# A change to a kernel

A Trainium2 kernel in Tile. Each change is traced through the code before it is run; then its result is given, and at the end why.

## The reference

~~~python
import jax, jax.numpy as jnp
from jax import lax
import numpy as np
D_MODEL = 1024
BATCH = 1
SEQ = 1024
DEPTH = 1
HGRN_EXPAND = 128
HGRN_WIDTH = D_MODEL
HGRN_HEADS = HGRN_WIDTH // HGRN_EXPAND
HGRN_HEAD_V = HGRN_WIDTH // HGRN_HEADS
HGRN_CHUNK = 16
POOL_WINDOWS = (2, 4, 8, 16)
POOL_GROUPS = len(POOL_WINDOWS)
POOL_WIDTH = D_MODEL
POOL_GROUP_DIM = POOL_WIDTH // POOL_GROUPS
D_FF = 4 * D_MODEL
IN_COLS = 4 * HGRN_WIDTH + POOL_WIDTH + 2 * D_MODEL
DEEPNORM_ALPHA = (2.0 * DEPTH) ** 0.25
DEEPNORM_BETA = (8.0 * DEPTH) ** -0.25
LN_EPS = 1e-5
RMS_EPS = 1e-6
kernel_name = "hgrn2_multiscale_pool_gated_hybrid_deepnorm"
def layer_norm(x, g, b):
    xf = x.astype(jnp.float32)
    mu = jnp.mean(xf, axis=-1, keepdims=True)
    var = jnp.mean(jnp.square(xf - mu), axis=-1, keepdims=True)
    y = (xf - mu) * lax.rsqrt(var + LN_EPS)
    return (y * g.astype(jnp.float32) + b.astype(jnp.float32)).astype(x.dtype)
def hgrn2_chunked(q, k, v, log_f):
    B, S, H, dk = q.shape
    dv = v.shape[-1]
    n = S // HGRN_CHUNK
    def to_chunks(t):
        return t.reshape(B, n, HGRN_CHUNK, H, t.shape[-1]).transpose(1, 0, 3, 2, 4)
    q, k, v, log_f = to_chunks(q), to_chunks(k), to_chunks(v), to_chunks(log_f)
    G = jnp.cumsum(log_f, axis=3)
    G_last = G[:, :, :, -1:, :]
    q_dec = q * jnp.exp(G)
    k_inv = k * jnp.exp(-G)
    k_to_end = k * jnp.exp(G_last - G)
    causal = jnp.tril(jnp.ones((HGRN_CHUNK, HGRN_CHUNK), dtype=bool))
    scores = jnp.einsum('nbhtd,nbhsd->nbhts', q_dec, k_inv)
    scores = jnp.where(causal, scores, 0.0)
    o_intra = jnp.einsum('nbhts,nbhsv->nbhtv', scores, v)
    def step(state, xs):
        q_c, k_c, v_c, decay_c = xs
        o_inter = jnp.einsum('bhtd,bhdv->bhtv', q_c, state)
        new_state = jnp.swapaxes(decay_c, -1, -2) * state + jnp.einsum('bhsd,bhsv->bhdv', k_c, v_c)
        return new_state, o_inter
    state0 = jnp.zeros((B, H, dk, dv), jnp.float32)
    _, o_inter = lax.scan(step, state0, (q_dec, k_to_end, v, jnp.exp(G_last)))
    o = o_intra + o_inter
    return o.transpose(1, 0, 3, 2, 4).reshape(B, S, H, dv)
def causal_multiscale_pool(v):
    B, S, _ = v.shape
    vg = v.reshape(B, S, POOL_GROUPS, POOL_GROUP_DIM).astype(jnp.float32)
    csum = jnp.cumsum(vg, axis=1)
    pos = jnp.arange(S)
    outs = []
    for g, w in enumerate(POOL_WINDOWS):
        c = csum[:, :, g]
        lagged = jnp.pad(c, ((0, 0), (w, 0), (0, 0)))[:, :S]
        count = jnp.minimum(pos + 1, w).astype(jnp.float32)[:, None]
        outs.append((c - lagged) / count - vg[:, :, g])
    return jnp.stack(outs, axis=2).astype(v.dtype)
def hybrid_mixer(x, w_in, lower_bound, hgrn_norm_g, w_a, w_pool, pool_scale, w_out):
    B, S, _ = x.shape
    proj = x @ w_in
    hw = HGRN_WIDTH
    splits = [hw, 2 * hw, 3 * hw, 4 * hw, 4 * hw + POOL_WIDTH, 4 * hw + POOL_WIDTH + D_MODEL]
    q, f_pre, i_val, o_gate, pool_v, gate_a, gate_b = jnp.split(proj, splits, axis=-1)
    qf = jax.nn.silu(q.astype(jnp.float32)) * (HGRN_EXPAND ** -0.5)
    lb = lower_bound.astype(jnp.float32)
    f = lb + (1.0 - lb) * jax.nn.sigmoid(f_pre.astype(jnp.float32))
    k = 1.0 - f
    log_f = jnp.log(f)
    shp = (B, S, HGRN_HEADS, HGRN_EXPAND)
    o = hgrn2_chunked(qf.reshape(shp), k.reshape(shp),
                      i_val.astype(jnp.float32).reshape(B, S, HGRN_HEADS, HGRN_HEAD_V), log_f.reshape(shp))
    o = o * lax.rsqrt(jnp.mean(jnp.square(o), axis=-1, keepdims=True) + RMS_EPS)
    o = o.reshape(B, S, hw) * hgrn_norm_g.astype(jnp.float32) * jax.nn.sigmoid(o_gate.astype(jnp.float32))
    a = o.astype(x.dtype) @ w_a
    pooled = causal_multiscale_pool(pool_v)
    b = jnp.einsum('bsgc,gcd->bsgd', pooled, w_pool).reshape(B, S, POOL_WIDTH) * pool_scale
    merged = jax.nn.sigmoid(gate_a) * a + jax.nn.sigmoid(gate_b) * b
    return merged @ w_out
def sq_relu_mlp(x, w_up, w_down):
    return jnp.square(jax.nn.relu(x @ w_up)) @ w_down
def setup_inputs(seed: int = 0) -> dict:
    key = jax.random.key(seed)
    ks = jax.random.split(key, 15)
    f32 = jnp.float32
    nrm = lambda k, s: jax.random.normal(k, s, f32)
    return {
        "x": nrm(ks[0], (BATCH, SEQ, D_MODEL)),
        "w_in": nrm(ks[1], (DEPTH, D_MODEL, IN_COLS)) * D_MODEL ** -0.5,
        "lb_logits": nrm(ks[2], (DEPTH + 1, HGRN_WIDTH)) * 0.5,
        "hgrn_norm_g": 1.0 + 0.05 * nrm(ks[3], (DEPTH, HGRN_WIDTH)),
        "w_a": nrm(ks[4], (DEPTH, HGRN_WIDTH, D_MODEL)) * HGRN_WIDTH ** -0.5,
        "w_pool": nrm(ks[5], (DEPTH, POOL_GROUPS, POOL_GROUP_DIM, POOL_GROUP_DIM)) * POOL_GROUP_DIM ** -0.5,
        "pool_scale": 1.0 + 0.05 * nrm(ks[6], (DEPTH, POOL_WIDTH)),
        "w_out": nrm(ks[7], (DEPTH, D_MODEL, D_MODEL)) * (D_MODEL ** -0.5) * DEEPNORM_BETA,
        "ln1_g": 1.0 + 0.05 * nrm(ks[8], (DEPTH, D_MODEL)),
        "ln1_b": 0.02 * nrm(ks[9], (DEPTH, D_MODEL)),
        "w_up": nrm(ks[10], (DEPTH, D_MODEL, D_FF)) * D_MODEL ** -0.5,
        "w_down": nrm(ks[11], (DEPTH, D_FF, D_MODEL)) * (D_FF ** -0.5) * DEEPNORM_BETA,
        "ln2_g": 1.0 + 0.05 * nrm(ks[12], (DEPTH, D_MODEL)),
        "ln2_b": 0.02 * nrm(ks[13], (DEPTH, D_MODEL)),
    }
def reference(x, w_in, lb_logits, hgrn_norm_g, w_a, w_pool, pool_scale, w_out,
              ln1_g, ln1_b, w_up, w_down, ln2_g, ln2_b):
    lower_bounds = jnp.cumsum(jax.nn.softmax(lb_logits.astype(jnp.float32), axis=0), axis=0)
    for l in range(DEPTH):
        mix = hybrid_mixer(x, w_in[l], lower_bounds[l], hgrn_norm_g[l], w_a[l], w_pool[l],
                           pool_scale[l], w_out[l])
        x = layer_norm(DEEPNORM_ALPHA * x + mix, ln1_g[l], ln1_b[l])
        x = layer_norm(DEEPNORM_ALPHA * x + sq_relu_mlp(x, w_up[l], w_down[l]), ln2_g[l], ln2_b[l])
    return x
_drawn_inputs = setup_inputs
def setup_inputs(seed=0):
    import zlib
    import numpy as np
    out = dict(_drawn_inputs(seed))
    spreads = {}
    factors = {'lb_logits': 6.24, 'hgrn_norm_g': 8.0, 'pool_scale': 4.593, 'ln1_b': 2.727, 'ln2_b': 2.755}
    for name, (base, spread) in spreads.items():
        noise = np.random.default_rng([zlib.crc32(name.encode()), seed]).standard_normal(out[name].shape)
        drawn = base * np.exp(spread * noise) if base else spread * noise
        out[name] = __import__('jax').numpy.asarray(drawn.astype(out[name].dtype))
    for name, factor in factors.items():
        out[name] = (out[name] * factor).astype(out[name].dtype)
    return out
~~~

## The kernel

This version passes the check below. Parts that the changes do not touch are left out, as marked.

~~~python
import math
from contextlib import ExitStack, contextmanager, nullcontext
import concourse.bass as bass
import concourse.tile as tile
from concourse import mybir
from concourse.masks import make_identity
from concourse._compat import with_exitstack
F32 = mybir.dt.float32
F32R = mybir.dt.float32r
U32 = mybir.dt.uint32
AF = mybir.ActivationFunctionType
ALU = mybir.AluOpType
_TC = dict(schedule_with_timeline_sim=True)
P = 128
S = 1024
D = 1024
FF = 4096
KT = D // P
HEADS = 8
HALF = 512
CH = HALF // P
SUB = 16
NB = HALF // SUB
# ... lines 24 to 30 stand in the diff
IDLE_PRODUCTS = 12
WINDOWS = (2, 4, 8, 16)
ALPHA = 2.0 ** 0.25
LN_EPS = 1e-5
RMS_EPS = 1e-6
QSCALE = float(P) ** -0.5
PSUM = bass.MemoryType.PSUM
@with_exitstack
def tile_hybrid_block(
    ctx: ExitStack,
    tc: tile.TileContext,
# ... lines 42 to 56 left out
):
    nc = tc.nc
    V, A, G, PE = nc.vector, nc.scalar, nc.gpsimd, nc.tensor
# ... lines 60 to 63 left out
    const = ctx.enter_context(tc.tile_pool(name="const", bufs=1))
# ... lines 65 to 67 left out
    pad = ctx.enter_context(tc.tile_pool(name="pad", bufs=1, side="right"))
    G.memset(pad.tile([P, 24], F32, name="pad_top"), 0.0)
# ... lines 70 to 72 left out
    def nm(s):
        seq[0] += 1
        return f"{s}_{seq[0]}"
    def act_tile():
        return act.tile([P, 2, HALF], F32R, tag="act", name=nm("act"))
    hg_tags = ["hg", "sc"]
    def ps_tile(tag="pj", bufs=4):
        if tag == "hg":
            hg_tags.append(hg_tags.pop(0))
            tag, bufs = hg_tags[-1], 1
        return pp.tile([P, HALF], F32, tag=tag, name=nm("ps_" + tag), bufs=bufs)
    def f(t):
        return t.bitcast(F32)
    def mm3(ps, terms):
        n = len(terms)
        for i, (wh, wl, xh, xl) in enumerate(terms):
            PE.matmul(ps, wh, xh, start=i == 0, stop=False)
            PE.matmul(ps, wh, xl, start=False, stop=False)
            PE.matmul(ps, wl, xh, start=False, stop=i == n - 1)
    def split_act(src):
        t = act_tile()
        hi, lo = t[:, 0], t[:, 1]
        A.copy(hi, src)
        V.tensor_sub(lo, src, f(hi))
        return hi, lo
    def split(src, tile_of):
        hi, lo = tile_of(), tile_of()
        A.copy(hi, src)
        V.tensor_sub(lo, src, f(hi))
        return hi, lo
    def split_into(t, src):
        hi = A.copy(t[:, 0], src)
        return V.tensor_sub(t[:, 1], src, f(t[:, 0])), hi
    ident = const.tile([P, P], F32, name="ident")
    make_identity(nc, ident)
    cmask = const.tile([P, P], F32, name="cmask")
    G.memset(cmask, 1.0)
    G.affine_select(
        out=cmask, in_=cmask, compare_op=ALU.is_ge, fill=0.0, base=0,
        pattern=[[1, P]], channel_multiplier=-1,
    )
    eps_rms = const.tile([P, 1], F32, name="eps_rms")
    G.memset(eps_rms, RMS_EPS)
    eps_ln = const.tile([P, 1], F32, name="eps_ln")
    G.memset(eps_ln, LN_EPS)
    inv_n = const.tile([P, HALO], F32, name="inv_n")
    for i in range(HALO):
        G.memset(inv_n[:, i : i + 1], 1.0 / (i + 1))
# ... lines 121 to 136 left out
    def first_tokens(name, *tags):
        for kp in range(CH):
            ps, _ = transposed(r[:CH], HALF if name == "a12" else 0, kp, tags[kp % len(tags)])
# ... lines 140 to 169 left out
    def w_blocks(src, c1, c2, tile_of=raw_tile):
        raw = tile_of(), tile_of()
        def load(*which):
            for kh in range(2):
                rows_of = src[kh * HALF : (kh + 1) * HALF, :].rearrange("(k p) c -> p k c", p=P)
                if c2 == c1 + P and len(which) == 2:
                    done = nc.sync.dma_start(
                        out=raw[kh].rearrange("p k n c -> p k (n c)"), in_=rows_of[:, :, c1 : c1 + 2 * P]
                    )
                else:
                    for n in which:
                        c = (c1, c2)[n]
                        done = nc.sync.dma_start(out=raw[kh][:, :, n], in_=rows_of[:, :, c : c + P])
            return done
        return raw, load
    def loaded_blocks(*args):
        raw, load = w_blocks(*args)
        load(0, 1)
        return raw
    def w_tile():
        return wq.tile([P, CH, P], F32R, tag="w", name=nm("w"), bufs=NW)
    def w_part(src):
        return split(src, w_tile)
    def w_diff(a, b):
        t = wq.tile([P, CH, P], F32, tag="t", name=nm("t"), bufs=2)
# ... lines 195 to 197 left out
    def c_wide(short=None):
        n_c[0] += short is None
        pool, n = (wq, 2) if (n_c[0] % 3 == 0 if short is None else short) else (ca, 4)
        return pool.tile([P, HALF + 2 * HALO], F32, tag="c", name=nm("c"), bufs=n)[:, : HALO + HALF]
    spare = []
    def c_tile(short=None):
        return spare.pop() if spare else c_wide(short)[:, HALO:]
    def c_soon():
        return c_tile(True)
    def c_late():
        return c_tile(False)
    def pair(raw, rooms, takes, pz_tag="pj", twin=False, pc_tag="pj"):
        b11, b12, b21, b22 = raw if len(raw) == 4 else (raw[kh][:, :, n] for kh in range(2) for n in range(2))
        c, ps = {}, {}
        def copied(room, ps):
            t = room()
            A.copy(t, ps)
# ... lines 215 to 234 left out
        def p1(w):
            ps["a"] = ps_tile()
            prod(ps["a"], w, "a11", True)
            c[11] = copied(rooms[0], ps["a"])
        def p2(w):
            ps["c"] = ps_tile(pc_tag, 4 if pc_tag == "pj" else 2)
            prod(ps["c"], w, "a12", True)
        def p7(w):
            ps["z"] = ps_tile(pz_tag, 4 if pz_tag == "pj" else 2)
            prod(ps["z"], w, "s3", True)
            with tc.high_priority(PRIO):
                takes[0](added(c[11], ps["c"]))
                c[22] = copied(rooms[2], ps["z"])
        def p6(w):
            prod(ps["a"], w, "s2", False)
            with tc.high_priority(PRIO):
# ... lines 251 to 253 left out
        def p4(w):
            prod(ps["z"], w, "a22", False)
            if not twin:
                with tc.high_priority(PRIO):
                    takes[2](added(c[21], ps["z"]))
        def p5(w):
            prod(ps["a"], w, "s1", False)
            with tc.high_priority(PRIO):
                takes[3](added(c[22], ps["a"]))
        def p3(w):
            prod(ps["a"], w, "s4", False)
            with tc.high_priority(PRIO):
# ... lines 266 to 268 left out
        def b_21():
            return w_part(b21)
        def b_22():
            return w_part(b22)
        return (
            ((t0,), ((t0, p1),)),
            ((b_21,), ((b_21, p2),)),
            *(
                (((t3,), ((t3, p7),)), ((t4,), ((t4, p4),)), ((t2,), ((t2, p6),)), ((t1,), ((t1, p5),)))
                if twin
                else (((t3, t2), ((t2, p6), (t3, p7))), ((t1, t4), ((t1, p5), (t4, p4))))
# ... lines 280 to 285 stand in the diff
            if made_now:
                made_now.pop(0)()
            with tc.issue_after(made_last[behind[i]]) if behind and behind[i] else nullcontext():
                ws = [{operand: operand() for operand in operands} for operands, _ in steps]
            for n in range(len(ws[0])):
                if made_now:
                    made_now.pop(0)()
# ... lines 293 to 298 stand in the diff
                with tc.issue_after(made_last[after]) if after else nullcontext():
                    second_tokens(name, tag)
            return made
        made = (
            (lambda: None, later("a22", "tr")), (later("s2", after="s3"),), (later("s1", after="s2"),),
            (later("s4", after="s1"),), (),
        )
        behind = (None, "s3", None, None, None)
        run(*(p[2 : 3] for p in pairs), made=made, behind=behind)
        run(third[:1])
        run(*(p[3 : 5] for p in pairs), made=made[1:], behind=behind[1:])
# ... lines 310 to 315 left out
    vd = [[dram(f"v{u}_{nh}", CH * HALF) for nh in range(2)] for u in range(2)]
    ca = ctx.enter_context(tc.tile_pool(name="ca", bufs=4, reuse_waits="tile"))
    wq = w_scope.enter_context(tc.tile_pool(name="wq", bufs=1, side="right", reuse_waits="tile"))
    with tc.tile_pool(name="xr", bufs=8, side="right", reuse_waits="tile") as xr:
# ... lines 320 to 324 left out
        ps = ps_tile("hg", 2)
        for _ in range(IDLE_PRODUCTS):
            PE.matmul(ps[:, P : 2 * P], ident, ident, start=True, stop=True)
        PE.transpose(ps[:, 0:32], prm_r, ident[0:32, 0:32])
        V.tensor_copy(prm, ps[:, 0:32])
        g_col, pscale = prm[:, 16:24], prm[:, 24:32]
# ... lines 331 to 336 left out
        A.activation(e01, e01, AF.Exp)
        V.tensor_add(lb, e01[:, 0:8], e01[:, 8:16])
        V.reciprocal(lb, lb)
        V.tensor_mul(lb, lb, e01[:, 0:8])
        V.tensor_scalar(one_lb, lb, -1.0, 1.0, ALU.mult, ALU.add)
# ... lines 342 to 351 left out
        def act_rows():
            return [f(act_tile()) for _ in range(2)]
        def wide_rows():
            return [xr.tile([P, CH, HALF], F32, tag="b", name=nm("b"), bufs=1)]
        def raw_tile_rows():
            return [raw_tile().rearrange("p k n c -> p (k n c)").rearrange("p (k c) -> p k c", c=HALF) for _ in range(2)]
# ... lines 358 to 366 left out
        for k0, k1 in ((0, 1), (1, 2), (2, 4)):
            load_x(0, slice(k0 * P, k1 * P))
            load_block(b11, 0, 0, (k0, k1))
        load_x(0, slice(HALF, D))
        load_block(b21, 1, 0)
        load_x(1, slice(0, HALF))
        load_block(b22, 1, 1)
        load_block(b12, 0, 1)
        load_x(1, slice(HALF, D))
# ... lines 376 to 378 left out
        def three(ps, w, name, k, c, first):
            t = slice(c * P, (c + 1) * P)
            th, tl = xp[name][k][:, 0, t], xp[name][k][:, 1, t]
            PE.matmul(ps, th, w[k][0], start=first, stop=False, skip_group_check=True)
            PE.matmul(ps, th, w[k][1], start=False, stop=False, skip_group_check=True)
            PE.matmul(ps, tl, w[k][0], start=False, stop=k == CH - 1, skip_group_check=True)
        chain = [ps_tile() for _ in range(CH)]
        def onto_chain(w, name, first, take):
            for k in range(CH):
                for c in range(CH):
                    three(chain[c], w, name, k, c, first and k == 0)
            with tc.high_priority(PRIO):
# ... lines 391 to 394 left out
                ps = ps_tile("hg", 2)
# ... lines 396 to 403 left out
        def copied(rooms, room):
            def take(c, ps):
                rooms[c] = room()
                A.copy(rooms[c], ps)
# ... lines 408 to 414 left out
        def take_p6(c, ps):
            made_last["p6"] = taken["s2", c] = V.tensor_add(c21[c], c21[c], ps).ins
# ... lines 417 to 420 left out
        def take_p3(c, ps):
            t = c_soon()
            A.copy(t, ps)
            put(0, 1, c, t)
        first_tokens("a11", "tr", "tr", "hg", "hg")
        w = parts(b11)
        first_tokens("a12", "tr")
# ... lines 428 to 430 left out
        second_tokens("s3", "tr")
# ... lines 432 to 436 left out
        second_tokens("a22", "tr")
        c22_rooms = iter(r[CH:])
        by_rows(w, "s3", copied(c22, lambda: next(c22_rooms)[:, :HALF]))
# ... lines 440 to 465 left out
    od = [[dram(f"o{h}_{u}") for u in range(2)] for h in range(HEADS)]
    ogd = [[dram(f"og{h}_{u}") for u in range(2)] for h in range(HEADS)]
    gad = [[dram(f"ga{j}_{u}") for u in range(2)] for j in range(8)]
    gbd = [[dram(f"gb{j}_{u}") for u in range(2)] for j in range(8)]
    pod = [[dram(f"po{j}_{u}") for u in range(2)] for j in range(8)]
    pbd = [[dram(f"pb{j}_{u}") for u in range(2)] for j in range(8)]
    osd = {name: [dram(f"{name}_{kp}") for kp in range(CH)] for name in ("s1", "s2", "s3", "s4")}
    merged = [[None] * KT for _ in range(2)]
# ... lines 474 to 478 left out
    def loaded(src, tile_of):
        t = tile_of()
        nc.sync.dma_start(out=t, in_=src)
        return t
    def o_operand(name):
        where = dict(a11=lambda kp: od[kp][0], a12=lambda kp: od[kp + CH][0], a22=lambda kp: od[kp + CH][1])
        for kp in range(CH):
            src = where[name](kp) if name in where else osd[name][kp]
            xp[name][kp] = act_tile()
            split_into(xp[name][kp], loaded(src, c_tile))
    def o_sums(kp, tile_of=c_tile):
        a11, a21, a12, a22 = (loaded(od[k][u], tile_of) for k, u in ((kp, 0), (kp, 1), (kp + CH, 0), (kp + CH, 1)))
        V.tensor_add(a22, a21, a22)
        V.tensor_sub(a21, a11, a21)
        V.tensor_sub(a11, a22, a11)
        V.tensor_sub(a12, a12, a11)
        for name, t in zip(("s3", "s2", "s1", "s4"), (a21, a11, a22, a12)):
            nc.sync.dma_start(out=osd[name][kp], in_=t)
    hg_scope = ExitStack()
    hgp = hg_scope.enter_context(tc.tile_pool(name="hgp", bufs=1, reuse_waits="tile"))
    mg_scope = ExitStack()
    with tc.tile_pool(name="tmp", bufs=1, side="right", reuse_waits="tile") as tmp:
# ... lines 501 to 513 stand in the diff
        def small(tag, shape, bufs=2):
            n = math.prod(shape[1:])
# ... lines 516 to 522 stand in the diff
            def take_f(u):
                def take(src):
                    t = fs[u] = fs[u] or tt("f")
                    A.activation(t, src, AF.Sigmoid)
                    A.activation(t, t, AF.Identity, bias=lb[:, h : h + 1], scale=one_lb[:, h : h + 1])
                return take
            def take_q(u):
                def take(src):
                    t = qs[u] = tt("q")
                    A.activation(t, src, AF.Sigmoid)
                    V.scalar_tensor_tensor(t, src, QSCALE, t, ALU.mult, ALU.mult)
                return take
            run(pair(
# ... lines 536 to 542 stand in the diff
        def output_gates(h):
            def take(dst, src=False):
                def put(t):
                    s = c_late() if src else t
                    A.activation(s, t, AF.Sigmoid)
                    nc.sync.dma_start(out=dst, in_=s)
                return put
            run(pair(
                loaded_blocks(w_in, 3 * D + h * P, 3 * D + (h + 1) * P), (c_soon, c_late, c_late),
                (take(ogd[h][0]), take(ogd[h + 1][0], True), take(ogd[h][1]), take(ogd[h + 1][1])),
            ))
        def gates(j):
            spare = j == KT - 1
            rooms = [lambda tag=tag: tt(tag) for tag in ("q", "f", "og")] if spare else (c_soon, c_late, c_late)
            def take(dst, src=None, more=None):
                def put(t):
                    s = (tt("v") if spare else c_late()) if src else t
                    more_of = loaded(more, lambda: tt("v")) if more is not None else None
                    A.activation(s, t, AF.Sigmoid)
                    if more_of is not None:
                        V.tensor_mul(s, s, more_of)
                    nc.sync.dma_start(out=dst if more is None else more, in_=s)
# ... lines 565 to 570 left out
        def pool_products(g):
            tags = iter(("q", "f", "og", "v") * 3)
            def room(dtype=F32):
                return tt(next(tags), dtype)
# ... lines 575 to 577 left out
            for u in range(2):
                pl = [split(loaded(pod[2 * g + i][u], room), row_tile) for i in range(2)]
                for i in range(2):
                    w = slice(i * P, (i + 1) * P)
                    j = 2 * g + i
                    t = room() if j == KT - 1 else loaded(gbd[j][u], room)
                    ps = ps_tile()
                    mm3(ps, [(wh[:, c, w], wl[:, c, w], *pl[c]) for c in range(2)])
                    if j == KT - 1:
                        A.activation(t, ps, AF.Copy, scale=pscale[:, j : j + 1])
                    else:
                        V.scalar_tensor_tensor(t, ps, pscale[:, j : j + 1], t, ALU.mult, ALU.mult)
                    nc.sync.dma_start(out=pbd[j][u], in_=t)
        def pooled(g):
            j, win = 2 * g, WINDOWS[g]
            def mean(c, u):
                for lo in (QUARTER, 0):
                    pv = c[:, lo : lo + HALO + QUARTER]
                    cur = pv
                    for lev in range(g + 1):
                        s = 1 << lev
                        nx = small("pA" if lev % 2 == 0 else "pC", [P, HALO + QUARTER + HALO], 1)[:, : HALO + QUARTER]
                        V.tensor_add(nx[:, 2 * s - 1 :], cur[:, 2 * s - 1 :], cur[:, s - 1 : HALO + QUARTER - s])
                        cur = nx
                    n = HALO
                    if u == 0 and lo == 0:
# ... lines 604 to 606 left out
                    V.scalar_tensor_tensor(pv[:, n:], cur[:, n:], 1.0 / win, pv[:, n:], ALU.mult, ALU.subtract)
# ... lines 608 to 610 left out
            before = small("bef", [P, HALO])
# ... lines 612 to 614 left out
            def first(c, i):
                G.memset(c[:, :HALO], 0.0)
# ... lines 617 to 621 left out
            def take_11(_):
                c = wide[0][0]
                A.copy(before, c[:, HALF:])
                first(c, 0)
            def take_21(_):
                c = wide[0][1]
                A.copy(c[:, :HALO], before)
                second(c, 0)
            def take_12(ps):
                c, c22 = c_wide(True), wide[1][1]
                A.copy(c[:, HALO:], ps)
                A.copy(c22[:, :HALO], c[:, HALF:])
                first(c, 1)
                second(c22, 1)
            run(pair(
                loaded_blocks(w_in, 4 * D + j * P, 4 * D + (j + 1) * P),
                (lambda: room(0, 0), lambda: room(0, 1), lambda: room(1, 1)), (take_11, take_12, take_21, lambda _: None),
            ))
        def blk(t):
            return t.rearrange("p (b s) -> p b s", s=SUB)
        def pairs_of(t):
            return t.rearrange("p (b e s) -> p b e s", e=2, s=SUB)
        def half64(t, e):
# ... lines 645 to 795 stand in the diff
        def mg_tile(tag, bufs):
            return lambda: (pk[0] if tag == "ga" else mg).tile([P, HALF], F32, tag=tag, name=nm(tag), bufs=bufs)
        pk, parked, wo = [], {}, []
        def out_row(raw, tile_of):
            hi, lo = tile_of()
            A.copy(hi, raw)
            V.tensor_sub(lo, raw, f(hi))
            wo.append((hi, lo))
        def parts_of(tile_of):
            def two():
                t = tile_of()
                return t[:, 0], t[:, 1]
            return two
        def gated(j, u, park):
            def take(src):
                t = loaded(gad[j][u], mg_tile("ga", 12))
                V.tensor_mul(t, t, src)
                V.tensor_add(t, t, loaded(pbd[j][u], mg_tile("gb", 2)))
# ... lines 814 to 818 left out
        def mg_raw():
            return mg.tile([P, CH, 2, P], F32, tag="raw", name=nm("raw"), bufs=3)
        def a_pair(p):
# ... lines 822 to 824 left out
            return pair(raw, (c_tile, room, room), takes, "hg", True)
# ... lines 826 to 828 left out
        def out_rows_of(*ks):
            for k in ks:
                out_row(loaded(w_out[k * P : (k + 1) * P, :HALF], mg_tile("gb", 2)), parts_of(act_tile))
# ... lines 832 to 840 left out
    with tc.tile_pool(name="pk", bufs=1, side="right", reuse_waits="tile") as parking:
# ... lines 842 to 849 left out
        for i, after in enumerate(then):
# ... lines 851 to 855 left out
    def stats(t, cc, st):
        V.bn_stats(st[:, cc], t[:, cc * HALF : (cc + 1) * HALF])
    def layer_norm(t, st, gamma, beta, fast=0):
        mv = stat.tile([P, 4], F32, tag="lmv", name=nm("lmv"), bufs=4)
        mean, rstd = mv[:, 0:1], mv[:, 2:3]
        V.bn_aggr(mv[:, 0:2], st)
        A.activation(rstd, mv[:, 1:2], AF.Sqrt, bias=eps_ln)
        if fast:
            parts = [slice(i, i + D // fast) for i in range(0, D, D // fast)]
            for w in parts:
                V.scalar_tensor_tensor(t[:, w], t[:, w], mean, gamma[:, w], ALU.subtract, ALU.mult)
            V.reciprocal(rstd, rstd)
            for w in parts:
                V.scalar_tensor_tensor(t[:, w], t[:, w], rstd, beta[:, w], ALU.mult, ALU.add)
            return
        V.reciprocal(rstd, rstd)
        V.tensor_scalar(mv[:, 3:4], mean, rstd, -1.0, ALU.mult, ALU.mult)
        A.activation(t, t, AF.Identity, bias=mv[:, 3:4], scale=rstd)
        V.tensor_mul(t, t, gamma)
        G.tensor_add(t, t, beta)
    def stat_tile():
        return stat.tile([P, 2, 6], F32, tag="lst", name=nm("lst"), bufs=8)
    def ln_params(tile_of, *srcs):
        out = []
        for src in srcs:
            out.append(tile_of())
            nc.scalar.dma_start(out=out[-1], in_=src.to_broadcast([P, D]))
        return out
    NP = FF // P // 2
    hid = [[hd.tile([P, HALF], F32, tag=f"h{i}_{s}", name=f"h{i}_{s}") for s in range(7)] for i in range(NP)]
    xd = [hd.tile([P, D], F32, tag=f"x{t}", name=f"x{t}") for t in range(8)]
    xt[0] = [c_tile() for _ in range(CH)]
    with tc.tile_pool(name="wo", bufs=1, side="right", reuse_waits="tile") as mp:
# ... lines 889 to 925 left out
    def down_rows(b, out):
        rows_of = w_down[b * M * 2 * P : (b + 1) * M * 2 * P, :].rearrange("(n s p) c -> s p n c", s=2, p=P)
        def load(s, n, behind):
            with tc.issue_after(behind.ins):
                nc.sync.dma_start(out=out[s][:, n : n + 2], in_=rows_of[s][:, n : n + 2])
        return [lambda behind, s=s, n=n: load(s, n, behind) for s in range(2) for n in range(0, M, 2)]
    with tc.tile_pool(name="up", bufs=1, side="right", reuse_waits="tile") as up:
# ... lines 933 to 943 left out
        def units(i, raw):
# ... lines 945 to 951 left out
            def last(src):
# ... lines 953 to 968 left out
            return pair(raw, (c_tile,) * 3, (take(0), last, take(2), take(3)), "hg", i < 2, "tr" if i == 2 else "pj")
# ... lines 970 to 972 left out
        for _, load in blocks:
# ... lines 974 to 994 left out
        for i in range(3, NP):
            raw, load = up_blocks(i)
# ... lines 997 to 1008 left out
        def turn(ring):
# ... lines 1010 to 1029 left out
        NBLK = NP // M
        banks = [[ps_tile() for _ in range(CH)], [ps_tile(tag, 2) for tag in ("hg", "hg", "tr", "tr")]]
# ... lines 1032 to 1096 left out
    for b in range(NBLK):
        if b:
            ws = ws_nxt
        last = b == NBLK - 1
# ... lines 1101 to 1126 left out
        _, _, chain, fresh, (_, nh) = ends[i]
# ... lines 1128 to 1140 left out
def kernel(**inputs):
# ... lines 1142 to 1148 left out
    for name in _INS:
        a = _np.ascontiguousarray(inputs[name])
        arrays[f"in_{name}_dram"] = a
        args.append(nc.dram_tensor(f"in_{name}_dram", a.shape, _mybir.dt.from_np(a.dtype), kind="ExternalInput").ap())
    for i, (shape, dtype) in enumerate(_OUTS):
        dt = _mybir.dt.from_np(_np.dtype(dtype))
        args.append(nc.dram_tensor(f"out_{i}_dram", shape, dt, kind="ExternalOutput").ap())
# ... lines 1156 to 1160 left out
~~~

## The check

Each version is built for the chip and then run in the instruction-level simulator with its race detector on. The run must end, and the outputs must be finite and agree with the reference within bounds. A version can fail by a data race, a semaphore race, a deadlock, NaN or inf, wrong values, a read of memory that it has not written, or a refusal by the build. The simulator fills memory that was never written with NaN and refuses most reads of bytes that still belong to an earlier tile. Tile gives a tile its slot at its first write; tiles of one tag take their slots in the order in which the code first writes them, while other ready work may be reordered; a deadlock over slots is found when the kernel is built. The race detector takes semaphore waits and drains, with what follows from them, as order. Queue order serves between TensorE's matmuls and transposes, except in the row-tile case below; on another engine it does not order a compute instruction's write after an earlier compute instruction's read, whatever the distance. It also counts as data races, when nothing orders them, two engines on one PSUM bank and 32-partition quadrant, reads included; two matmuls from different row tiles of one tiling mode into one bank and quadrant; and two Pool instructions in which different Q7 cores both read or both write the same 16 partitions, the cores being counted from each operand's start partition. A wait on an engine's compute instruction covers its earlier compute instructions. Most reads of SBUF or PSUM bytes last written under another tensor's name are refused, padding included.

## Change 1, to the kernel above

~~~diff
--- before.py
+++ after.py
@@ -24,7 +24,14 @@
 HALO = 16
 LINE = 16
 NW = 10
-PRIO_LAST = 3000
+PER_HALF = 8.9
+TURN_BACK = 4
+TURNS_AHEAD = 3
+ORDER = (
+    ("inputs", 1), ("pooled", 0), ("gates", 0), ("inputs", 2), ("output_gates", 2), ("inputs", 3), ("pooled", 1),
+    ("gates", 1), ("inputs", 4), ("output_gates", 4), ("inputs", 5), ("pooled", 2), ("gates", 2), ("inputs", 6),
+    ("output_gates", 6), ("pooled", 3), ("inputs", 7), ("gates", 3), ("gates", 4), ("gates", 5), ("gates", 6),
+)
 PRIO_WHOLE = 6000
 QUARTER = HALF // 2
 PRIO = 60
@@ -280,6 +287,7 @@
             ),
             ((b_22,), ((b_22, p3),)),
         )
+    turning = [iter(())]
     def run(*pairs, made=(), behind=()):
         for i, steps in enumerate(zip(*pairs)):
             made_now = list(made[i]) if made else []
@@ -293,6 +301,7 @@
                 for w, (_, products) in zip(ws, steps):
                     operand, product = products[n]
                     product(w[operand])
+                    next(turning[0], None)
     def run_second(pairs, third):
         def later(name, tag=None, after=None):
             def made():
@@ -501,13 +510,13 @@
         starts = hgp.tile([P, NB // 2, SUB], F32, name="starts")
         G.memset(starts, 0.0)
         G.memset(starts[:, :, 0:1], 1.0)
-        att = [hgp.tile([P, CH, P], F32, name=f"att{i}") for i in range(1)]
-        for t in att:
-            G.memset(t, 0.0)
+        att = hgp.tile([P, CH, P], F32, name="att")
+        G.memset(att, 0.0)
         hg_tags.remove("sc")
         sc = pp.tile([P, HALF], F32, tag="sc", name="sc", bufs=1)
         V.memset(sc, 0.0)
-        RINGS = dict(q=3, f=3, og=2, v=2, tA=2, tC=2, st=2)
+        first_of = starts.rearrange("p b s -> p (b s)")
+        RINGS = dict(q=3, f=3, og=2, v=2, tA=2, tH=2, st=2)
         def tt(tag, dtype=F32):
             pool = tmp if tag in ("q", "f", "og", "v") else hgp
             return pool.tile([P, HALF], dtype, tag=tag, name=nm(tag), bufs=RINGS.get(tag, 1))
@@ -516,7 +525,7 @@
             t = hgp.tile([P, max(n, LINE)], F32, tag=tag, name=nm(tag), bufs=bufs)[:, :n]
             return t if len(shape) == 2 else t.rearrange("p (a b) -> p a b", b=shape[2])
         def head_inputs(h, behind=()):
-            fs, qs = [None, None], [None, None]
+            fs, qs = inputs[h] = [None, None], [None, None]
             def room_f():
                 fs[1] = tt("f")
                 return fs[1]
@@ -536,7 +545,6 @@
                 loaded_blocks(w_in, h * P, D + h * P), (c_soon, c_late, room_f),
                 (take_q(0), take_f(0), take_q(1), take_f(1)),
             ), behind=behind)
-            return fs, qs
         def values(h, u):
             src = vd[u][h // CH].rearrange("p (c d) -> p c d", d=HALF)[:, :, h % CH * P : (h % CH + 1) * P]
             return loaded(src, lambda: tmp.tile([P, CH, P], F32, tag="v", name=nm("v"), bufs=RINGS["v"]))
@@ -645,151 +653,205 @@
             return t.rearrange("p (c e b s) -> p c e b s", e=2, b=2, s=2 * SUB)[:, :, e]
         def bc(a, shape):
             return a.unsqueeze(len(a.shape)).to_broadcast(shape)
-        def hgrn(h, u, ft, q, v, og, state):
-            fd = tt("tA")
-            for i in range(2):
-                w = slice(i * QUARTER, (i + 1) * QUARTER)
-                V.tensor_tensor_scan(fd[:, w], starts.rearrange("p b s -> p (b s)"), ft[:, w], 1.0, ALU.max, ALU.mult)
-            k = ft
-            A.activation(k, ft, AF.Identity, bias=cmask[:, P - 1 : P], scale=-1.0)
-            r = tt("tC")
-            for i in range(CH):
-                w = slice(i * P, (i + 1) * P)
-                V.reciprocal(r[:, w], fd[:, w])
-            T = small("T", [P, NB])
-            G.tensor_copy(T, blk(fd)[:, :, SUB - 1])
-            T2 = T.rearrange("p (b e) -> p b e", e=2)
-            p32 = small("p32", [P, CH, 4])
-            p32f = p32.rearrange("p c b -> p (c b)")
-            G.tensor_mul(p32f, T2[:, :, 0], T2[:, :, 1])
-            p64 = small("p64", [P, CH, 2])
-            p32p = p32f.rearrange("p (b e) -> p b e", e=2)
-            G.tensor_mul(p64.rearrange("p c e -> p (c e)"), p32p[:, :, 0], p32p[:, :, 1])
-            dec = small("dec", [P, CH])
-            G.tensor_mul(dec, p64[:, :, 0], p64[:, :, 1])
-            eq = small("eq", [P, CH, 4])
-            G.memset(eq[:, :, 0:1], 1.0)
-            G.tensor_copy(eq[:, :, 1], p32[:, :, 0])
-            G.tensor_copy(eq[:, :, 2], p64[:, :, 0])
-            G.tensor_mul(eq[:, :, 3], p64[:, :, 0], p32[:, :, 2])
-            ek = small("ek", [P, CH, 4])
-            G.memset(ek[:, :, 3:4], 1.0)
-            G.tensor_copy(ek[:, :, 2], p32[:, :, 3])
-            G.tensor_copy(ek[:, :, 1], p64[:, :, 1])
-            G.tensor_mul(ek[:, :, 0], p64[:, :, 1], p32[:, :, 1])
-            V.tensor_mul(q, q, fd)
-            kc = tt("tD")
-            V.tensor_mul(kc, k, r)
-            kr = tt("tE")
-            V.tensor_mul(blk(kr), blk(kc), bc(T, [P, NB, SUB]))
-            A.copy(pairs_of(kc)[:, :, 0], pairs_of(kr)[:, :, 0])
-            qc = tt("tF")
-            A.copy(pairs_of(qc)[:, :, 1], pairs_of(q)[:, :, 1])
-            V.tensor_mul(
-                pairs_of(qc)[:, :, 0], pairs_of(q)[:, :, 0],
-                bc(pairs_of(r)[:, :, 0, SUB - 1], [P, NB // 2, SUB]),
-            )
-            V.tensor_mul(pairs_of(q)[:, :, 1], pairs_of(q)[:, :, 1], bc(T2[:, :, 0], [P, NB // 2, SUB]))
-            V.tensor_mul(pairs_of(kr)[:, :, 0], pairs_of(kr)[:, :, 0], bc(T2[:, :, 1], [P, NB // 2, SUB]))
-            q64 = hgp.tile([P, CH, 2, 32], F32, tag="q64", name=nm("q64"))
-            k64 = hgp.tile([P, CH, 2, 32], F32, tag="k64", name=nm("k64"))
-            A.copy(q64[:, :, 0], half64(q, 1)[:, :, 0])
-            V.tensor_mul(q64[:, :, 1], half64(q, 1)[:, :, 1], bc(p32[:, :, 2], [P, CH, 32]))
-            A.copy(k64[:, :, 1], half64(kr, 0)[:, :, 1])
-            V.tensor_mul(k64[:, :, 0], half64(kr, 0)[:, :, 0], bc(p32[:, :, 1], [P, CH, 32]))
-            qi = tt("tA")
-            b32 = lambda t: t.rearrange("p (b s) -> p b s", s=32)
-            V.tensor_mul(b32(qi), b32(q), bc(eq.rearrange("p c b -> p (c b)"), [P, 16, 32]))
-            ke = tt("tC")
-            V.tensor_mul(b32(ke), b32(kr), bc(ek.rearrange("p c b -> p (c b)"), [P, 16, 32]))
-            pt = ps_tile("tr", 2)
-            for c in range(CH - u):
-                PE.transpose(pt[:, c * P : (c + 1) * P], ke[:, c * P : (c + 1) * P], ident)
-            ket = tt("tH")
-            A.copy(ket[:, : (CH - u) * P], pt[:, : (CH - u) * P])
-            ds = ps_tile("hg", 2)
-            for c in range(CH - u):
-                PE.matmul(ds[:, c * P : (c + 1) * P], ket[:, c * P : (c + 1) * P], v[:, c], start=True, stop=True)
-            st = tt("st")
-            for c in range(CH - u):
-                o = st[:, c * P : (c + 1) * P]
-                if state is None and c == 0:
-                    V.tensor_copy(o, ds[:, 0:P])
+        def chunk(c):
+            return slice(c * P, (c + 1) * P)
+        def b32(t):
+            return t.rearrange("p (b s) -> p b s", s=32)
+        class Half:
+            def __init__(self, h, u, before):
+                self.h, self.u, self.before = h, u, before
+            def prepare(self):
+                h, u = self.h, self.u
+                ft, q = inputs[h][0][u], inputs[h][1][u]
+                fd = tt("tA")
+                for i in range(2):
+                    w = slice(i * QUARTER, (i + 1) * QUARTER)
+                    V.tensor_tensor_scan(fd[:, w], first_of, ft[:, w], 1.0, ALU.max, ALU.mult)
+                to_end = tt("tC")
+                G.memset(to_end[:, HALF - 1 :], 1.0)
+                yield
+                V.tensor_tensor_scan(
+                    to_end[:, HALF - 2 : QUARTER - 1 : -1], ft[:, HALF - 1 : QUARTER : -1], first_of[:, 1:],
+                    1.0, ALU.mult, ALU.max,
+                )
+                V.tensor_tensor_scan(
+                    to_end[:, QUARTER - 1 :: -1], ft[:, QUARTER : 0 : -1], first_of, 0.0, ALU.mult, ALU.max,
+                )
+                k = ft
+                A.activation(k, ft, AF.Identity, bias=cmask[:, P - 1 : P], scale=-1.0)
+                rT = small("rT", [P, NB])
+                V.reciprocal(rT, blk(fd)[:, :, SUB - 1])
+                rT2 = rT.rearrange("p (b e) -> p b e", e=2)
+                T = small("T", [P, NB])
+                G.tensor_copy(T, blk(fd)[:, :, SUB - 1])
+                T2 = T.rearrange("p (b e) -> p b e", e=2)
+                p32 = small("p32", [P, CH, 4])
+                p32f = p32.rearrange("p c b -> p (c b)")
+                G.tensor_mul(p32f, T2[:, :, 0], T2[:, :, 1])
+                p64 = small("p64", [P, CH, 2])
+                p32p = p32f.rearrange("p (b e) -> p b e", e=2)
+                G.tensor_mul(p64.rearrange("p c e -> p (c e)"), p32p[:, :, 0], p32p[:, :, 1])
+                self.dec = small("dec", [P, CH])
+                G.tensor_mul(self.dec, p64[:, :, 0], p64[:, :, 1])
+                self.eq = eq = small("eq", [P, CH, 4])
+                G.memset(eq[:, :, 0:1], 1.0)
+                G.tensor_copy(eq[:, :, 1], p32[:, :, 0])
+                G.tensor_copy(eq[:, :, 2], p64[:, :, 0])
+                G.tensor_mul(eq[:, :, 3], p64[:, :, 0], p32[:, :, 2])
+                ek = small("ek", [P, CH, 4])
+                G.memset(ek[:, :, 3:4], 1.0)
+                G.tensor_copy(ek[:, :, 2], p32[:, :, 3])
+                G.tensor_copy(ek[:, :, 1], p64[:, :, 1])
+                G.tensor_mul(ek[:, :, 0], p64[:, :, 1], p32[:, :, 1])
+                yield
+                V.tensor_mul(q, q, fd)
+                self.kr = kr = tt("tE")
+                V.tensor_mul(kr, k, to_end)
+                yield
+                self.kc = kc = tt("tD")
+                A.copy(pairs_of(kc)[:, :, 0], pairs_of(kr)[:, :, 0])
+                V.tensor_mul(pairs_of(kc)[:, :, 1], pairs_of(kr)[:, :, 1], bc(rT2[:, :, 1], [P, NB // 2, SUB]))
+                self.qc = qc = tt("tF")
+                A.copy(pairs_of(qc)[:, :, 1], pairs_of(q)[:, :, 1])
+                V.tensor_mul(pairs_of(qc)[:, :, 0], pairs_of(q)[:, :, 0], bc(rT2[:, :, 0], [P, NB // 2, SUB]))
+                yield
+                V.tensor_mul(pairs_of(q)[:, :, 1], pairs_of(q)[:, :, 1], bc(T2[:, :, 0], [P, NB // 2, SUB]))
+                V.tensor_mul(pairs_of(kr)[:, :, 0], pairs_of(kr)[:, :, 0], bc(T2[:, :, 1], [P, NB // 2, SUB]))
+                self.ke = ke = to_end
+                V.tensor_mul(b32(ke), b32(kr), bc(ek.rearrange("p c b -> p (c b)"), [P, 16, 32]))
+                yield
+                self.q64 = q64 = hgp.tile([P, CH, 2, 32], F32, tag="q64", name=nm("q64"))
+                self.k64 = k64 = hgp.tile([P, CH, 2, 32], F32, tag="k64", name=nm("k64"))
+                A.copy(q64[:, :, 0], half64(q, 1)[:, :, 0])
+                V.tensor_mul(q64[:, :, 1], half64(q, 1)[:, :, 1], bc(p32[:, :, 2], [P, CH, 32]))
+                A.copy(k64[:, :, 1], half64(kr, 0)[:, :, 1])
+                V.tensor_mul(k64[:, :, 0], half64(kr, 0)[:, :, 0], bc(p32[:, :, 1], [P, CH, 32]))
+                self.q = q
+            def turn_keys(self):
+                n = CH - self.u
+                pt = ps_tile("tr", 2)
+                for c in range(n):
+                    PE.transpose(pt[:, chunk(c)], self.ke[:, chunk(c)], ident)
+                self.ket = tt("tH")
+                A.copy(self.ket[:, : n * P], pt[:, : n * P])
+            def scores(self):
+                def score(part, lo, keys, queries):
+                    PE.matmul(sc[part : part + 32, lo : lo + queries.shape[-1]], keys, queries, start=True, stop=True)
+                for c in range(CH):
+                    for b in range(4):
+                        lo = c * P + b * 32
+                        score(b * 32, lo, self.kc[:, lo : lo + 32], self.qc[:, lo : lo + 32])
+                for c in range(CH):
+                    for b in (0, 2):
+                        lo = c * P + b * 32
+                        score(b * 32, lo + 32, self.kr[:, lo : lo + 32], self.q[:, lo + 32 : lo + 64])
+                for c in range(CH):
+                    PE.matmul(
+                        sc[0:64, c * P + 64 : (c + 1) * P],
+                        self.k64[:, c].rearrange("p a b -> p (a b)"),
+                        self.q64[:, c].rearrange("p a b -> p (a b)"),
+                        start=True, stop=True,
+                    )
+                V.copy_predicated(
+                    att, cmask.bitcast(U32).unsqueeze(1).to_broadcast([P, CH, P]),
+                    sc.rearrange("p (c t) -> p c t", t=P),
+                )
+            def far_queries(self):
+                self.qi = tt("tA")
+                V.tensor_mul(b32(self.qi), b32(self.q), bc(self.eq.rearrange("p c b -> p (c b)"), [P, 16, 32]))
+            def prev(self, c):
+                if c:
+                    return self.st[:, chunk(c - 1)]
+                return self.before.st[:, chunk(CH - 1)] if self.u else None
+            def states(self):
+                n = CH - self.u
+                ds = ps_tile("hg", 2)
+                for c in range(n):
+                    PE.matmul(ds[:, chunk(c)], self.ket[:, chunk(c)], self.v[:, c], start=True, stop=True)
+                self.st = tt("st")
+                for c in range(n):
+                    o, prev = self.st[:, chunk(c)], self.prev(c)
+                    if prev is None:
+                        V.tensor_copy(o, ds[:, chunk(c)])
+                    else:
+                        V.scalar_tensor_tensor(o, prev, self.dec[:, c : c + 1], ds[:, chunk(c)], ALU.mult, ALU.add)
+            def load(self):
+                self.v = values(self.h, self.u)
+            def outputs(self):
+                self.og = loaded(ogd[self.h][self.u], lambda: tt("og"))
+                o = ps_tile("hg", 2)
+                for c in range(CH):
+                    w, prev = chunk(c), self.prev(c)
+                    PE.matmul(o[:, w], att[:, c], self.v[:, c], start=True, stop=prev is None)
+                    if prev is not None:
+                        PE.matmul(o[:, w], self.qi[:, w], prev, start=False, stop=True)
+                ss = small("ss", [P, CH])
+                self.on = on = tt("tH")
+                for c in range(CH):
+                    A.activation(on[:, chunk(c)], o[:, chunk(c)], AF.Square, accum_out=ss[:, c : c + 1])
+                A.activation(ss, ss, AF.Sqrt, bias=eps_rms, scale=1.0 / P)
+                V.reciprocal(ss, ss)
+                for c in range(CH):
+                    A.activation(on[:, chunk(c)], o[:, chunk(c)], AF.Copy, scale=ss[:, c : c + 1])
+            def turn_outputs(self):
+                pt = ps_tile("tr", 2)
+                for c in range(CH):
+                    PE.transpose(pt[:, chunk(c)], self.on[:, chunk(c)], ident)
+                V.scalar_tensor_tensor(self.og, pt, g_col[:, self.h : self.h + 1], self.og, ALU.mult, ALU.mult)
+                nc.sync.dma_start(out=od[self.h][self.u], in_=self.og)
+        def recurrence():
+            def half(n, before):
+                return Half(*divmod(n, 2), before) if n < 2 * HEADS else None
+            now, old, at = half(0, None), None, 0.0
+            now.load()
+            for _ in now.prepare():
+                yield
+            for _ in range(TURNS_AHEAD):
+                yield
+            for n in range(2 * HEADS + 1):
+                if old:
+                    old.outputs()
+                if now:
+                    now.turn_keys()
+                    now.scores()
+                yield
+                if now:
+                    now.far_queries()
+                nxt = half(n + 1, now) if now else None
+                pieces = nxt.prepare() if nxt else iter(())
+                at += PER_HALF
+                for turn in range(1, round(at) - round(at - PER_HALF)):
+                    if turn == TURN_BACK:
+                        if old:
+                            old.turn_outputs()
+                        if now:
+                            now.states()
+                        if nxt:
+                            nxt.load()
+                        if old and old.u and old.h >= CH:
+                            last = old.h == HEADS - 1
+                            tags = iter(("tD", "tE", "tF", "tC"))
+                            o_sums(old.h - CH, (lambda: tt(next(tags))) if last else c_tile)
+                    else:
+                        next(pieces, None)
+                    yield
+                for _ in pieces:
+                    pass
+                now, old = nxt, now
+        inputs = [None] * HEADS
+        head_inputs(0, (None, None, "p6", None, None))
+        with tc.manual_schedule(engines={mybir.EngineType.PE}):
+            turns = turning[0] = recurrence()
+            output_gates(0)
+            for what, j in ORDER:
+                if what == "inputs":
+                    head_inputs(j)
                 else:
-                    prev = state[:, 3 * P :] if c == 0 else st[:, (c - 1) * P : c * P]
-                    V.scalar_tensor_tensor(o, prev, dec[:, c : c + 1], ds[:, c * P : (c + 1) * P], ALU.mult, ALU.add)
-            def score(part, lo, keys, queries):
-                PE.matmul(sc[part : part + 32, lo : lo + queries.shape[-1]], keys, queries, start=True, stop=True)
-            for c in range(CH):
-                for b in range(4):
-                    lo = c * P + b * 32
-                    score(b * 32, lo, kc[:, lo : lo + 32], qc[:, lo : lo + 32])
-            for c in range(CH):
-                for b in (0, 2):
-                    lo = c * P + b * 32
-                    score(b * 32, lo + 32, kr[:, lo : lo + 32], q[:, lo + 32 : lo + 64])
-            for c in range(CH):
-                PE.matmul(
-                    sc[0:64, c * P + 64 : (c + 1) * P],
-                    k64[:, c].rearrange("p a b -> p (a b)"),
-                    q64[:, c].rearrange("p a b -> p (a b)"),
-                    start=True, stop=True,
-                )
-            at = att[(2 * h + u) % 1]
-            V.copy_predicated(
-                at, cmask.bitcast(U32).unsqueeze(1).to_broadcast([P, CH, P]),
-                sc.rearrange("p (c t) -> p c t", t=P),
-            )
-            o = ps_tile("hg", 2)
-            for c in range(CH):
-                w = slice(c * P, (c + 1) * P)
-                first = state is None and c == 0
-                PE.matmul(o[:, w], at[:, c], v[:, c], start=True, stop=first)
-                if not first:
-                    prev = state[:, 3 * P :] if c == 0 else st[:, (c - 1) * P : c * P]
-                    PE.matmul(o[:, w], qi[:, w], prev, start=False, stop=True)
-            ss = small("ss", [P, CH])
-            on = tt("tH")
-            for c in range(CH):
-                w = slice(c * P, (c + 1) * P)
-                A.activation(on[:, w], o[:, w], AF.Square, accum_out=ss[:, c : c + 1])
-            A.activation(ss, ss, AF.Sqrt, bias=eps_rms, scale=1.0 / P)
-            V.reciprocal(ss, ss)
-            for c in range(CH):
-                w = slice(c * P, (c + 1) * P)
-                A.activation(on[:, w], o[:, w], AF.Copy, scale=ss[:, c : c + 1])
-            pt = ps_tile("tr", 2)
-            for c in range(CH):
-                PE.transpose(pt[:, c * P : (c + 1) * P], on[:, c * P : (c + 1) * P], ident)
-            V.scalar_tensor_tensor(og, pt, g_col[:, h : h + 1], og, ALU.mult, ALU.mult)
-            nc.sync.dma_start(out=od[h][u], in_=og)
-            return st
-        EXTRAS = {(h, 1): (("pooled", h),) for h in range(4)}
-        EXTRAS[4, 1] = (("gates", 0),)
-        EXTRAS[5, 1] = ("gates", 1), ("o_sums", 0)
-        EXTRAS[6, 1] = ("gates", 2), ("o_sums", 1)
-        EXTRAS[7, 0] = (("gates", 3),)
-        EXTRAS[7, 1] = (
-            ("gates", 4), ("o_sums", 2), ("pool_products", 0), ("gates", 5), ("pool_products", 1), ("gates", 6), ("pool_products", 2), ("pool_products", 3), ("gates", 7),
-        )
-        nxt = head_inputs(0, (None, None, "p6", None, None))
-        output_gates(0)
-        for h in range(HEADS):
-            fs, qs = nxt
-            state = None
-            for u in range(2):
-                v, og = values(h, u), loaded(ogd[h][u], lambda: tt("og"))
-                with tc.high_priority(PRIO_LAST) if (h, u) == (HEADS - 1, 1) else nullcontext():
-                    state = hgrn(h, u, fs[u], qs[u], v, og, state)
-                    if (h, u) == (HEADS - 1, 1):
-                        tags = iter(("tD", "tE", "tF", "tC"))
-                        o_sums(h - CH, lambda: tt(next(tags)))
-                if h + 1 < HEADS and u:
-                    nxt = head_inputs(h + 1)
-                    if h % 2:
-                        output_gates(h + 1)
-                for what, j in EXTRAS.get((h, u), ()):
-                    dict(gates=gates, pooled=pooled, pool_products=pool_products, o_sums=o_sums)[what](j)
+                    dict(gates=gates, pooled=pooled, output_gates=output_gates)[what](j)
+            for _ in turns:
+                pass
+            for what, j in (("pool_products", 0), ("pool_products", 1), ("pool_products", 2), ("pool_products", 3), ("gates", 7)):
+                dict(gates=gates, pool_products=pool_products)[what](j)
         hg_scope.close()
         hg_tags.append("sc")
         mg = mg_scope.enter_context(tc.tile_pool(name="mg", bufs=1, reuse_waits="tile"))
~~~

### Trace

1. Hunks in order.
 - Constants: `PRIO_LAST` goes; `PER_HALF`, `TURN_BACK`, `TURNS_AHEAD`, `ORDER` arrive.
 - `run`: `next(turning[0], None)` after every product.
 - hgp setup: one `att`; `first_of` is a [P,256] view of `starts`; tag tC goes from 2 slots to 1, tH from 1 to 2.
 - `head_inputs` stores into `inputs[h]`.
 - `hgrn` becomes `Half`, with a reverse scan `to_end` (tC), small `rT`, and `ke` placed in `to_end`.
 - `recurrence()` spreads halves 0..15 over the products; PE follows code order in `manual_schedule`.

2. Does the reverse scan cover every byte with matching shapes? The memset writes column 511. Scan one writes 510..256 (255 columns) from ft 511..257 (255) and `first_of[:, 1:]` (255). Scan two writes 255..0 (256) from ft 256..1 (256) and `first_of` (256). All 512 columns are written. The state is `(f*state) max first`. In scan one, i=15 writes column 495, where first_of[16]=1, so block 30 ends with 1. Scan two starts from 0.0 and the max with 1 gives column 255 = 1. Since f is at most 1, each reset is exactly 1. A step of -1 is an ordinary DVE step; how the builder parses a negative slice is not printed.

3. Algebra. Old kr = k/fd*T = k times the product of later f in the block, which is `kr = k*to_end`. Old kc on odd blocks was k/fd = kr/T, now `rT2[:, :, 1]`; even blocks copy kr as before. qc even blocks used r at column SUB-1, now `rT2[:, :, 0]`. Both kc and qc are emitted before `q` and `kr` are rescaled in place. `ke` is written into `to_end` after kr consumed it. k overwrites ft only after both scans are emitted, and Tile adds the cross-engine waits. Values match. 1/T spans just 16 factors, as the reference's exp(-G) does.

4. Turn arithmetic. A pair has 1+1+2+2+1 = 7 products, hence 7 calls. `prepare` yields 5 times and TURNS_AHEAD 3, so iteration 0 yields first at call 9, and iteration n at 9+round(8.9n). An iteration has 8 or 9 yields, so turn 4 always occurs. `prepare(n+1)` starts one call later, at 10+round(8.9n).

5. Are inputs there when `prepare` reads `inputs[h]`? Inputs for head h finish at call 14 (h=1), 35, 49, 70, 84, 105, 126 (h=7). Reads start at 19, 37, 54 or 55, 72, 90, 108, 126. The tight one is h=7: round(115.7)=116 gives 126. `product(w[operand])` runs before `next`, so p3's take is already written in code when call 126 reads it. It holds by zero calls, but it holds.

6. Output gates: `ogd` for heads 0, 2, 4, 6 is complete at calls 7, 42, 77, 112; the first `outputs` reads come at 18, 53 or 54, 89, 125. Each gate row is written before it is read.

7. Ring q=3. q(h,1) is first written at the pair's product 6 (p4) and needs q(2h-2), last read in `far_queries`. For h=1 that is call 10 before product 13; h=3 call 46 before product 48; h=5 call 81 before product 83; h=7 call 117 before 125. q(h,0), at product 4, needs q(2h-3): h=3 call 37 before 46, h=5 call 72 before 81. The f tiles die at `kr`, piece 3 of prepare, well earlier. The ring drains.

8. Other rings.
 - tC=1: to_end(n) is last read by `turn_keys(n)`, before prepare(n+1).
 - tD, tE, tF, q64, k64: last read in `scores(n)`, before their next writes.
 - tA=2: at qi(n), qi(n-1) was already read by `old.outputs()`; fd(n+1) meets only qi(n).
 - tH=2: on(n-1) and ket(n) coexist, and both are consumed at turn 4.
 - st=2: st(n) of u=0 is last read by outputs(n+1), emitted at the start of iteration n+2; st(n+2) comes at its turn 4.
 - v=2: v(n+2) loads after outputs(n).
 - dec, eq: two slots, read one iteration on at most.
 - att: outputs(n-1) reads it before scores(n) rewrites it.

9. PSUM. pj 4 + tr 2 + hg 1 + sc 1 = 8 banks. `hg_tags` holds only "hg" here, so o(n-1) and ds(n) share one slot; o(n-1) is drained by the Copy activations emitted before `states(n)`. Interleaved pair products sit in pj banks, so a start flag there cannot clear bits in hg; the Trainium skill's PSUM page limits the clear to one bank and the written quadrants. Within `o`, each chunk's start is followed at once by its accumulating product.

10. State edges. `prev(0)` for u=0 is None: a copy, and a lone product with stop. For u=1 it is `before.st[:, chunk(3)]`, written because u=0 makes 4 chunks. u=1 makes 3, and reads chunks 0..2. No unwritten state is read.

11. `o_sums` now falls inside pairs. Can four c tiles deadlock? They come at iterations 10, 12, 14, turn 4: calls 102, 120, 138. Call 102 follows product 4 of inputs 6: c11 is consumed by p7, leaving c21 in `ca`; up to 3 more fit 4 slots, and up to 2 fit `wq`. Call 138 follows product 5 of gates 4: only c21 remains. Call 120 follows product 1 of inputs 7: c11 is live in `wq` (2 slots), so `o_sums(1)` may take only one from `wq` while c11 is held. With `n_c` at 0 before, its numbers are 5..8, and only 6 goes to `wq`: fits. A starting count congruent to 1 mod 3 would make two, and the second would only wait until c11 is consumed by p7. Uses of default `c_tile` in left-out lines are unseen; printed uses before this point pass True or False.

12. The last `o_sums` is at iteration 16, when half 15 no longer needs tD, tE, tF, tC; od[7][1] was just stored by `turn_outputs`. `half(16)` is None and every use is guarded. `pool_products` and gates 7, which take the q, f, og, v rings, come after the turns drain.

13. Space: tC and tH swap 2048 bytes; `rT` adds 256 bytes. The total cannot be formed. The operands of the Pool ops all start at partition 0, so the cores do not cross.

14. Weighing: no printed line yields a fault. The riskiest access is prepare(14) reading head 7's f at call 126, closed by `product(w[operand])` preceding `next(turning[0], None)`. The residual risk is build acceptance of the reversed slices. The forecast is a pass.

Verdict before the run: it passes the check (chance of passing: 77 in 100).

### Result

The version passed the check.

## Why change 1 passed

A near version produced NaN or inf:

~~~text
NonfiniteError: og0_0_914 has 65536 nan elements, 100%
~~~

From that version to this one:

~~~diff
--- before.py
+++ after.py
@@ -778,6 +778,6 @@
             def load(self):
                 self.v = values(self.h, self.u)
+            def outputs(self):
                 self.og = loaded(ogd[self.h][self.u], lambda: tt("og"))
-            def outputs(self):
                 o = ps_tile("hg", 2)
                 for c in range(CH):
~~~

The risky place is a DRAM read whose position in code now depends on a generator. `turns = turning[0] = recurrence()` stands just before `output_gates(0)`, and `run` calls `next(turning[0], None)` after each product. The first call, made inside `output_gates(0)` after its first product, runs `now.load()`. Gate rows are stored only by later products of that pair: `take(ogd[h][0])` fires in `p7`, the fourth.

Here `load` fetches only `values`. `self.og = loaded(ogd[self.h][self.u], lambda: tt("og"))` stands in `outputs`, first reached at call 18, after the pair's seven products. For heads 2, 4 and 6 the pairs end at calls 42, 77 and 112, and the reads come at 53 or 54, 89 and 125.

The near version differs only in having that line in `load`. The read of `ogd[0][0]` then precedes its store in code, so no dependency on that store can exist. The message names `og0_0`, the name `dram(f"og{h}_{u}")` gives that row, and 65536 NaN elements are 128 × 512, the whole row. The deciding rule comes from the code's own order and from the message: a buffer must be written earlier in code than it is read, and the simulator fills memory never written with NaN.

The trace in hindsight. The forecast was right. Step 6 decided it: it sets each gate pair's last call against the `outputs` call that reads it, and the near run broke exactly that order.

Step 11 guessed the starting `n_c` and left-out uses of `c_tile`; step 2 left the build's handling of reversed slices open. The pass settles both for the build and the simulator; a chip was not run.

To carry over. When straight-line code becomes a generator advanced from inside the loops that produce its inputs, count the call at which each DRAM load is emitted and check that the matching store is written earlier, starting with the very first call.
